# A change to a kernel

A Trainium2 kernel in Tile. Each change is traced through the code before it is run; then its result is given, and at the end why.

## The inputs

From the reference program:

~~~python
D_MODEL = 1024
BATCH = 1
SEQ = 128
DEPTH = 2
DEC_BATCH = 1
DEC_SEQ = 512
PAST_LEN = 128
GRID_W = 64
MIX_WIDTH = D_MODEL
POOL_WIDTH = MIX_WIDTH // 4
POOL_WINDOWS = (2, 4, 8, 16)
POOL_GROUPS = len(POOL_WINDOWS)
POOL_GROUP_DIM = POOL_WIDTH // POOL_GROUPS
CONV_WIDTH = MIX_WIDTH // 4
GQA_WIDTH = MIX_WIDTH // 4
GQA_HEAD_DIM = 64
GQA_HEADS = GQA_WIDTH // GQA_HEAD_DIM
GQA_KV_HEADS = 2
GQA_GROUP = GQA_HEADS // GQA_KV_HEADS
DIFF_WIDTH = MIX_WIDTH - POOL_WIDTH - CONV_WIDTH - GQA_WIDTH
DIFF_HEADS = 4
DIFF_HEAD_DIM = DIFF_WIDTH // DIFF_HEADS // 2
FFN_DIM = 2816
N_MOD = 9
ROPE_THETA = 10000.0
Q_BLOCK = 128
NORM_EPS = 1e-6
MIX_IN = int(sum(IN_SIZES))
IN_SPLITS = [int(v) for v in np.cumsum(IN_SIZES)[:-1]]
kernel_name = "hybrid_pool_conv_gqa_diffattn_dit_step"
~~~

The reference program's inputs, by name, type and shape:

~~~text
x_prompt: float32 [1, 128, 1024]
x_sample: float32 [1, 512, 1024]
cache_gqa_k: float32 [1, 2, 2, 128, 64]
cache_gqa_v: float32 [1, 2, 2, 128, 64]
cache_diff_k: float32 [1, 2, 4, 128, 64]
cache_diff_v: float32 [1, 2, 4, 128, 64]
c: float32 [1, 1024]
c_ctx: float32 [1024]
w_ada: float32 [2, 1024, 9216]
b_ada: float32 [2, 9216]
norm_ffn1: float32 [2, 1024]
norm_mix: float32 [2, 1024]
norm_ffn2: float32 [2, 1024]
w_ffn1_in: float32 [2, 1024, 5632]
w_ffn1_out: float32 [2, 2816, 1024]
w_ffn2_in: float32 [2, 1024, 5632]
w_ffn2_out: float32 [2, 2816, 1024]
w_mix_in: float32 [2, 1024, 2304]
pool_w: float32 [2, 4, 64, 64]
pool_scale: float32 [2, 256]
conv_w: float32 [2, 3, 256]
gqa_q_norm: float32 [2, 64]
gqa_k_norm: float32 [2, 64]
diff_lambda: float32 [2, 4, 32]
diff_subln: float32 [2, 64]
w_mix_out: float32 [2, 1024, 1024]
final_norm: float32 [1024]
~~~

## The kernel

This version passes the check below. Parts that the changes do not touch are left out, as marked.

~~~python
import math
from contextlib import ExitStack
import numpy as np
import concourse.bass as bass
import concourse.tile as tile
from concourse import mybir
from concourse._compat import with_exitstack
F32 = mybir.dt.float32
F32R = mybir.dt.float32r
AF = mybir.ActivationFunctionType
# ... lines 11 to 16 stand in the diff
NL = 512
N = NC + NL
TX = N + 4
FFN = 2816
NP = 22
HP = 11
NMOD = 9
EPS = 1e-6
UW = TX
HN = N // 2
HX = TX // 2
SEGS = ((0, 0, NC), (1, NC, N))
PV_BADA = 0
PV_NORM = PV_BADA + L * 72
# ... lines 31 to 33 left out
PV_QN = PV_CONV + L * 6
PV_KN = PV_QN + L
PV_SUB = PV_KN + L
PV_N = PV_SUB + L
GQA_SWAP = [(i + 16) % 32 for i in range(32)]
DIFF_SWAP = [(i // 16) * 16 + (i + 8) % 16 for i in range(32)]
class Pump:
# ... lines 41 to 44 left out
    def step(self, n=1):
        for _ in range(n):
            if self.q:
                self.q.pop(0)()
@with_exitstack
def hybrid_step(ctx: ExitStack, tc: tile.TileContext, x_in, cc_in, w_ada, pv_in, lam_in, w_fin, w_fout, w_min, w_mout,
                cache_in, ident_in, rope_in, cnt_in, sel_in,
                y_out, ngk, ngv, ndk, ndv):
    nc = tc.nc
# ... lines 54 to 62 stand in the diff
    dp = ctx.enter_context(tc.tile_pool(name="dp", bufs=2, space=bass.MemoryType.DRAM))
    uid = [0]
    def nm(s):
# ... lines 66 to 84 stand in the diff
    def mm(out, lhsT, rhs, start, stop):
        PE.matmul(out, lhsT, rhs, start=start, stop=stop)
    x = [C([128, N], name="x") for _ in range(KT)]
    cc = C([128, KT, 2], name="cc")
    nc.sync.dma_start(cc, cc_in)
    pv = C([128, PV_N], name="pv")
    nc.sync.dma_start(pv, pv_in)
    ident = C([128, 128], name="ident")
    nc.sync.dma_start(ident, ident_in)
# ... lines 94 to 97 left out
    for k in range(KT):
# ... lines 99 to 102 left out
        raw = wp.tile([128, 1024], F32, tag="raw", name=nm("raw"), bufs=3)
        nc.sync.dma_start(raw[:, :n], src)
        return raw
    def load_w(src, n):
        raw = load_raw(src, n)
        hi = wp.tile([128, 1024], F32R, tag="hi", name=nm("hi"), bufs=2)
        lo = wp.tile([128, 1024], F32R, tag="lo", name=nm("lo"), bufs=2)
        S.activation(hi[:, :n], raw[:, :n], AF.Copy)
        V.tensor_tensor(out=lo[:, :n], in0=raw[:, :n], in1=hi[:, :n], op=ALU.subtract)
        return hi, lo
# ... lines 113 to 118 left out
        V.tensor_tensor(out=dst_lo, in0=src, in1=dst_hi, op=ALU.subtract)
# ... lines 120 to 122 left out
    for l in range(L):
        base = l * 128
        pr = T()[:, :64]
        V.tensor_tensor(out=pr[:, 0:32], in0=lv[:, base:base + 32], in1=lv[:, base + 32:base + 64], op=ALU.mult)
        V.tensor_tensor(out=pr[:, 32:64], in0=lv[:, base + 64:base + 96], in1=lv[:, base + 96:base + 128], op=ALU.mult)
        e = sm(2)
        V.tensor_reduce(out=e, in_=pr.rearrange("p (a b) -> p a b", a=2), axis=AX.X, op=ALU.add)
# ... lines 130 to 133 left out
        V.scalar_tensor_tensor(out=lm, in0=e2[:, 1:2], scalar=-init, in1=e2[:, 0:1], op0=ALU.add, op1=ALU.subtract)
# ... lines 135 to 144 left out
        raw = wp.tile([128, 1024], F32, tag="raw", name=nm("raw"), bufs=3)
        nc.sync.dma_start(raw.rearrange("p (k n) -> p k n", k=2), ada_src(l, c, q))
        return raw.rearrange("p (k n) -> p k n", k=2)
    def ada_direct(l, c):
        ps = PH()
        for q in range(4):
            raw = ada_load(l, c, q)
            for k in range(2):
                mm(ps[0:2, :], sc[:, 2 * q + k, :], raw[:, k, :], q == 0 and k == 0, q == 3 and k == 1)
        row = T()
        V.tensor_copy(row[0:2, :512], ps[0:2, :])
        pt = PH()
        for b in range(4):
            PE.transpose(pt[:, 2 * b:2 * b + 2], row[0:2, b * 128:(b + 1) * 128], ident[0:2, 0:2])
        m = C([128, 4, 2], name="mod")
        V.tensor_tensor(out=m, in0=pt[:, 0:8].rearrange("p (b c) -> p b c", b=4), in1=bada(l, c), op=ALU.add)
        mods[l][c] = m
    def ada_steps(l, c):
        acc = []
        def quarter(q):
# ... lines 165 to 171 stand in the diff
                    if q == 0 and k == 0:
                        V.tensor_scalar(out=acc[i], in0=raw[:, k, :], scalar1=s, scalar2=None, op0=ALU.mult)
                    else:
                        V.scalar_tensor_tensor(out=acc[i], in0=raw[:, k, :], scalar=s, in1=acc[i], op0=ALU.mult, op1=ALU.add)
        def fin():
            ps = PH()
            for b in range(4):
                for i in range(2):
                    mm(ps[:, 2 * b + i:2 * b + i + 1], acc[i][:, b * 128:(b + 1) * 128], ones, True, True)
# ... lines 181 to 184 left out
    def scale_tiles(l, sub):
# ... lines 186 to 194 left out
    def gate_tiles(l, sub):
        if sub == 1:
            return [mods[l][2 * (3 * sub + 2) + h] for h in range(2)]
        r = []
        for h in range(2):
            t = C([128, 4, 2], name="gate")
            V.tensor_scalar(out=t, in0=mods[l][2 * (3 * sub + 2) + h], scalar1=0.5, scalar2=None, op0=ALU.mult)
            r.append(t)
        return r
    class Norm:
# ... lines 205 to 218 left out
        def tile(self, d):
            sq = T()
            S.activation(sq[:, :N], x[d], AF.Square)
            if d == 0:
                self.acc = sq
            else:
                n = sq
                G.tensor_tensor(out=n[:, :N], in0=sq[:, :N], in1=self.acc[:, :N], op=ALU.add)
                self.acc = n
            if self.final:
                return
            hi, lo = U(), U()
            for c, a, b in SEGS:
                s = self.scl[d // 4][:, d % 4, c:c + 1]
                S.activation(hi[:, a:b], x[d][:, a:b], AF.Copy, scale=s)
                V.scalar_tensor_tensor(out=lo[:, a:b], in0=x[d][:, a:b], scalar=s, in1=hi[:, a:b],
                                       op0=ALU.mult, op1=ALU.subtract)
            G.tensor_copy(hi[:, N:TX], self.shc[d // 4][:, 0, d % 4, :])
            G.tensor_copy(lo[:, N:TX], self.shc[d // 4][:, 1, d % 4, :])
            self.xp[d] = (hi, lo)
        def stats(self):
            ps = PH()
# ... lines 241 to 252 stand in the diff
    def rsqrt(ps, n, inv):
        t = sm(n)
        V.tensor_scalar(out=t, in0=ps, scalar1=inv, scalar2=EPS, op0=ALU.mult, op1=ALU.add)
        r = sm(n)
        G.tensor_tensor(out=r, in0=t, in1=mhalf[:, :n], op=ALU.pow)
        return r
    def mm3(ps, hn, hi, lo, kn, acts, start=True, stop=True):
        for k in range(kn):
            w0, w1 = hi[:, k * 128:(k + 1) * 128], lo[:, k * 128:(k + 1) * 128]
            ah, al = acts[k]
            for p, (w, a) in enumerate(((w0, ah), (w0, al), (w1, ah))):
                for h in range(2):
                    mm(ps[h][:, :hn], w, a[:, h * hn:(h + 1) * hn],
                       start and k == 0 and p == 0, stop and k == kn - 1 and p == 2)
    def v2(t):
        return t[:, :TX].rearrange("p (a b) -> p a b", a=2)
    def x_update(d, ps, gate):
        g = gate[d // 4]
        for c, h, a, b in ((0, 0, 0, NC), (1, 0, NC, HN), (1, 1, 0, HN)):
            xs = x[d][:, h * HN + a:h * HN + b]
            V.scalar_tensor_tensor(out=xs, in0=ps[h][:, a:b], scalar=g[:, d % 4, c:c + 1], in1=xs,
                                   op0=ALU.mult, op1=ALU.add)
    def ffn(l, sub, norm, nxt, pump, prate):
        wi = w_fin[l * 2 + (0 if sub == 0 else 1)]
        wo = w_fout[l * 2 + (0 if sub == 0 else 1)]
        acts = [None] * NP
        credit = [0.0]
        def tick(v):
            credit[0] += v * prate
            while credit[0] >= 1.0:
# ... lines 283 to 293 stand in the diff
            g, u = ts
            for c, a, b in SEGS:
                S.activation(g[:, a:b], g[:, a:b], AF.Silu, bias=g[:, N + c:N + c + 1])
            for c, a, b in SEGS:
                V.scalar_tensor_tensor(out=u[:, a:b], in0=u[:, a:b], scalar=u[:, N + c:N + c + 1], in1=g[:, a:b],
                                       op0=ALU.add, op1=ALU.mult)
            hi, lo = U(), U()
            split(hi[:, :N], lo[:, :N], u[:, :N])
            acts[i] = (hi, lo)
            tick(2.0)
        def out(h, d, gate, nx):
            ps = PS()
            pieces = ((0, 6), (6, HP))
            for k0, k1 in pieces:
                hi, lo = load_w(wo[d, :, (h * HP + k0) * 128:(h * HP + k1) * 128], (k1 - k0) * 128)
                mm3([ps[:, 0], ps[:, 1]], HN, hi, lo, k1 - k0, acts[h * HP + k0:h * HP + k1], k0 == 0, k1 == HP)
            x_update(d, ps=[ps[:, 0], ps[:, 1]], gate=gate)
# ... lines 311 to 351 stand in the diff
                S.activation(dst[:, off[c]:off[c] + b - a], t[:, a:b], AF.Identity, bias=t[:, N + c:N + c + 1])
        def seg(c, off):
# ... lines 354 to 362 stand in the diff
            biased(u, t, POFF)
            G.tensor_tensor(out=a[:, 1:PW], in0=u[:, 0:PW - 1], in1=u[:, 1:PW], op=ALU.add)
            r = slice(64, 128)
            if j == 0:
                G.tensor_tensor(out=b[r, 2:PW - 1], in0=a[r, 1:PW - 2], in1=a[r, 3:PW], op=ALU.add)
            else:
                G.tensor_tensor(out=b[:, 2:PW - 1], in0=a[:, 1:PW - 2], in1=a[:, 3:PW], op=ALU.add)
                G.tensor_tensor(out=a[:, 4:PW - 3], in0=b[:, 2:PW - 5], in1=b[:, 6:PW - 1], op=ALU.add)
                G.tensor_tensor(out=b[r, 8:PW - 7], in0=a[r, 4:PW - 11], in1=a[r, 12:PW - 3], op=ALU.add)
            p = U(F32)
            for g, (rs, s_) in enumerate(((slice(0, 64), a), (r, b))):
                w = 2 << (2 * j + g)
                for c, s0, s1 in SEGS:
                    S.activation(p[rs, s0:s1], s_[rs, seg(c, POFF)], AF.Copy, scale=1.0 / w)
                    o = POFF[c]
                    for e, (d0, x0) in enumerate(((s0, o), (s1 - 8, o + s1 - s0 - 8))):
                        G.tensor_tensor(out=p[rs, d0:d0 + 8], in0=s_[rs, x0:x0 + 8], in1=cnt[rs, j, e * 8:e * 8 + 8], op=ALU.mult)
            for c, s0, s1 in SEGS:
                G.tensor_tensor(out=p[:, s0:s1], in0=p[:, s0:s1], in1=u[:, seg(c, POFF)], op=ALU.subtract)
            return p
        def pool_second(j, p):
            wh = sp.tile([128, 2, 128], F32R, tag="kc", name=nm("pw"), bufs=2)
            split(wh[:, 0, :], wh[:, 1, :], cache["pw"][:, j * 128:(j + 1) * 128])
            ph, pl = T(F32R), T(F32R)
            split(ph[:, :N], pl[:, :N], p[:, :N])
            yh, yl = U(), U()
            s_ = pv[:, PV_PSC + l * 2 + j:PV_PSC + l * 2 + j + 1]
            for h in range(2):
                ps = PF()
                hs = slice(h * HN, (h + 1) * HN)
                mm(ps[:, :HN], wh[:, 0, :], ph[:, hs], True, False)
                mm(ps[:, :HN], wh[:, 1, :], ph[:, hs], False, False)
                mm(ps[:, :HN], wh[:, 0, :], pl[:, hs], False, True)
                S.activation(yh[:, hs], ps[:, :HN], AF.Copy, scale=s_)
                V.scalar_tensor_tensor(out=yl[:, hs], in0=ps[:, :HN], scalar=s_, in1=yh[:, hs], op0=ALU.mult, op1=ALU.subtract)
            y[j] = (yh, yl)
# ... lines 399 to 409 stand in the diff
            for c, a, b in SEGS:
                V.scalar_tensor_tensor(out=u[:, seg(c, COFF)], in0=tcg[:, a:b], scalar=tcg[:, N + c:N + c + 1], in1=hh[:, a:b],
                                       op0=ALU.add, op1=ALU.mult)
            b0 = PV_CONV + l * 6 + j
            w = [pv[:, b0 + 2 * i:b0 + 2 * i + 1] for i in range(3)]
            v = U(F32)
            S.activation(v[:, 1:CW - 1], u[:, 0:CW - 2], AF.Copy, scale=w[0])
            S.activation(hh[:, 1:CW - 1], u[:, 1:CW - 1], AF.Copy, scale=w[1])
            G.tensor_tensor(out=v[:, 1:CW - 1], in0=v[:, 1:CW - 1], in1=hh[:, 1:CW - 1], op=ALU.add)
# ... lines 419 to 425 stand in the diff
            ys[j] = v
            yield
        def conv_split(j, v):
            yh, yl = U(), U()
# ... lines 430 to 432 left out
        def y_split(j, yt):
            yh, yl = U(), U()
            split(yh[:, :N], yl[:, :N], yt[:, :N])
            y[j] = (yh, yl)
        def ropes(i):
            cs, sn = U(F32), U(F32)
# ... lines 439 to 447 left out
        def cache_values(vc, vts, c0):
            for i in range(2):
                split(vts[i][:, c0:c0 + 64], vts[i][:, c0 + 64:c0 + 128], vc[:, i * 64:(i + 1) * 64])
        def values(t, out_dram, vts, vctx, l0):
            nc.sync.dma_start(out_dram, t[:, :NC])
            pa, pb = PH(), PH()
            for jt in range(5):
                dst = pa[:, jt * 128:(jt + 1) * 128] if jt < 4 else pb[:, 0:128]
                PE.transpose(dst, t[:, NC * ((jt + 1) % 5):NC * ((jt + 1) % 5) + 128], ident)
            for i in range(2):
                dv = vts[i][:, l0:l0 + 512].rearrange("p (j w) -> p j w", j=4)
                src = pa.rearrange("p (j w) -> p j w", j=4)[:, :, i * 64:(i + 1) * 64]
                split(dv[:, :, 0:64], dv[:, :, 64:128], src)
                split(vctx[i][:, 0:64], vctx[i][:, 64:128], pb[:, i * 64:(i + 1) * 64])
        def vctx_tiles():
            return [sp.tile([128, 128], F32R, tag="vc", name=nm("vc"), bufs=6) for _ in range(2)]
# ... lines 464 to 474 stand in the diff
                for i, (q, k) in enumerate(prods):
                    mm(s[:, h, :HN], q, k[:, h * HN:(h + 1) * HN], i == 0, i == len(prods) - 1)
            m = sm(1)
            V.tensor_reduce(out=m, in_=s[:, :, :HN], axis=AX.XY, op=ALU.max, negate=True)
            if nscale is not None:
# ... lines 480 to 486 stand in the diff
            V.reciprocal(r, z)
            return e, r
        def pv_half(es, vt, yt, base, hq):
            o = PH()
            todo = []
            def flush():
                for c, i, p, a in todo.pop(0):
                    mm(o[:, :256], vt[:, c * 128:(c + 1) * 128], a[:, i * 256:(i + 1) * 256],
                       c == 0 and p == 0, c == 4 and p == 1)
            for c0, cn in ((0, 2), (2, 2), (4, 1)):
                pt = PH()
                for i in range(cn):
                    for qi in range(2):
                        PE.transpose(pt[:, i * 256 + qi * 128:i * 256 + qi * 128 + 128],
                                     es[qi][:, (c0 + i) * 128:(c0 + i + 1) * 128], ident)
                hi, lo = PT(), PT()
                split(hi[:, :cn * 256], lo[:, :cn * 256], pt[:, :cn * 256])
                if todo:
                    flush()
                todo.append([(c0 + i, i, p, a) for i in range(cn) for p, a in enumerate((hi, lo))])
            flush()
            ob = 64 - base
            t2 = sp.tile([128, 256], F32, tag="c2", name=nm("c2"), bufs=2)
            S.activation(t2[base:base + 64, :], o[ob:ob + 64, :256], AF.Copy)
            q0 = NC + hq * 256
            V.tensor_tensor(out=yt[base:base + 64, q0:q0 + 256], in0=o[base:base + 64, :256], in1=t2[base:base + 64, :], op=ALU.add)
        def ctx_pv(es, vctx, yt, bases):
            n = len(es)
            pt = PH()
            for h in range(n):
                PE.transpose(pt[:, h * 128:(h + 1) * 128], es[h], ident)
            hi, lo = PT(), PT()
            split(hi[:, :n * 128], lo[:, :n * 128], pt[:, :n * 128])
            o = PH()
            for h in range(n):
                hs = slice(h * 128, (h + 1) * 128)
                mm(o[:, hs], vctx[h], hi[:, hs], True, False)
                mm(o[:, hs], vctx[h], lo[:, hs], False, True)
            for h, base in enumerate(bases):
                hs = slice(h * 128, (h + 1) * 128)
                ob = 64 - base
                t2 = sp.tile([128, 256], F32, tag="c2", name=nm("c2"), bufs=2)
                S.activation(t2[base:base + 64, :128], o[ob:ob + 64, hs], AF.Copy)
                V.tensor_tensor(out=yt[base:base + 64, 0:NC], in0=o[base:base + 64, hs], in1=t2[base:base + 64, :128], op=ALU.add)
        gvts = [U() for _ in range(2)]
        cache_values(cache["gv"], gvts, 0)
        gkh, gkl = U(), U()
# ... lines 534 to 562 stand in the diff
            V.tensor_scalar(out=bq, in0=t0[:, N:N + 2], scalar1=qn, scalar2=None, op0=ALU.mult)
            sq = T()
            for c, a, b in SEGS:
# ... lines 566 to 571 stand in the diff
            r8 = sp.tile([128, 10], F32, tag="rq8", name=nm("rq8"), bufs=2)
            V.tensor_scalar(out=r8, in0=r, scalar1=0.125, scalar2=None, op0=ALU.mult)
# ... lines 574 to 583 stand in the diff
            for e in range(2):
                q0, q1 = U(), U()
                S.activation(q0[:, :N], gq[j][:, :N], AF.Copy, scale=sel[:, e:e + 1])
                V.scalar_tensor_tensor(out=q1[:, :N], in0=gq[j][:, :N], scalar=sel[:, e:e + 1], in1=q0[:, :N],
                                       op0=ALU.mult, op1=ALU.subtract)
                Q.append((q0, q1))
            gq[j] = None
            yt = U(F32)
            s = PH()
            for e in range(2):
                q0, q1 = Q[e]
                for i, (a, k) in enumerate(((q0, 0), (q0, 1), (q1, 0))):
                    mm(s[:, e * 128:(e + 1) * 128], a[:, 0:NC], kx[:, k, :], i == 0, i == 2)
# ... lines 597 to 603 stand in the diff
            V.reciprocal(r, z)
# ... lines 605 to 612 stand in the diff
                    es = []
                    for qi in range(2):
# ... lines 615 to 625 stand in the diff
        dvts = [None, None]
        dvcx = [None, None]
        dq, dk, dy = [None] * 2, [None] * 2, [None] * 2
        def bc(dst, src):
            nc.sync.dma_start(dst, src.bitcast(F32).unsqueeze(1).to_broadcast([128, 2, src.shape[-1]]))
        def diff_prep(j):
            if dropes[0] is None:
                dropes[0] = ropes(1)
            dvts[j] = [U() for _ in range(2)]
            cache_values(cache["dv"][:, j * 128:(j + 1) * 128], dvts[j], 512)
            dvcx[j] = vctx_tiles()
            kch = sp.tile([128, 2, 128], F32R, tag="kc", name=nm("kc"), bufs=2)
            split(kch[:, 0, :], kch[:, 1, :], cache["dk"][:, j * 128:(j + 1) * 128])
            kd = dk[j] = dp.tile([128, 4, 768], F32, tag="kd", name=nm("kd"))
# ... lines 640 to 646 stand in the diff
            rope(kf, *dropes[0], DIFF_SWAP)
            kh, kl = T(F32R), T(F32R)
            split(kh[:, :N], kl[:, :N], kf[:, :N])
# ... lines 650 to 656 stand in the diff
            for c, a, b in SEGS:
                S.activation(t[:, a:b], t[:, a:b], AF.Identity, bias=bq[:, c:c + 1], scale=sc_)
            rope(t, *dropes[0], DIFF_SWAP)
            qh, ql = T(F32R), T(F32R)
            split(qh[:, :N], ql[:, :N], t[:, :N])
            qv = qd.rearrange("p (a b) t -> p a b t", b=2)
# ... lines 663 to 671 stand in the diff
            r = []
            for c in range(2):
# ... lines 674 to 680 stand in the diff
        def diff_head(hd, st, yt):
            j, h = hd // 2, hd % 2
            s = PH()
            for c, (q, k) in enumerate(st):
# ... lines 685 to 691 stand in the diff
            V.reciprocal(r, z)
# ... lines 693 to 700 stand in the diff
                    qs = slice(NC + (2 * hq + qi) * 128, NC + (2 * hq + qi + 1) * 128)
                    (e0, r0), (e1, r1) = [soft_unit(((q[:, qs], k[:, NC:]),), 1.0, None) for q, k in st]
                    r2 = sm(1)
                    V.tensor_tensor(out=r2, in0=r1, in1=lam[l], op=ALU.mult)
                    S.activation(e0[:, :N], e0[:, :N], AF.Copy, scale=r0)
# ... lines 706 to 712 stand in the diff
            S.activation(sq[:, :N], yt[:, :N], AF.Square)
# ... lines 714 to 734 stand in the diff
            if nx is None:
                ps = [PF(), PF()]
            else:
                p = PS()
                ps = [p[:, 0], p[:, 1]]
            mm3(ps, HN, hi, lo, k1 - k0, y[k0:k1])
            x_update(d, ps, gate)
            if nx is not None:
                nx.tile(d)
        def weave(main, fill, n, m):
            i = done = 0
            for _ in main:
                i += 1
                while done < min(m, i * m // n):
                    next(fill, None)
# ... lines 750 to 770 stand in the diff
                y_split(4 + j, gy[j])
                yield
# ... lines 773 to 784 stand in the diff
        t = C([128, 1], name="subc")
        V.tensor_scalar(out=t, in0=pv[:, PV_SUB + l:PV_SUB + l + 1], scalar1=1.0 - (0.8 - 0.6 * math.exp(-0.3 * l)),
                        scalar2=None, op0=ALU.mult)
        subc.append(t)
    for c in (2, 3, 0, 1):
        ada_direct(0, c)
    pump = Pump()
# ... lines 792 to 798 stand in the diff
    ada_all(0, (4, 5, 8, 9, 6, 7, 10, 11, 14, 15, 12, 13))
    cache = load_cache(0)
    nx = ffn(0, 0, nx, lambda: Norm(0, 1), pump, 0.8)
    pump.step(1000)
    nx = mix(0, nx, lambda: Norm(0, 2), cache)
# ... lines 804 to 806 left out
    nx = ffn(0, 2, nx, lambda: (pump.step(8), Norm(1, 0))[1], pump, 0.8)
    pump.step(1000)
    ada_all(1, (10, 11, 14, 15, 12, 13, 16, 17))
    nx = ffn(1, 0, nx, lambda: Norm(1, 1), pump, 0.55)
# ... lines 811 to 816 stand in the diff
                               op0=ALU.mult, op1=ALU.mult)
        nc.sync.dma_start(y_out[:, d, :], o[:, :N])
def _tables():
    rope = np.zeros((2, 2, 128, NL), np.float32)
    row = np.repeat(np.arange(NL // 64), 64).astype(np.float32)
    col = np.tile(np.arange(64), NL // 64).astype(np.float32)
    for i, dim in enumerate((64, 32)):
        q = dim // 4
        inv = (np.float32(1.0) / (np.float32(10000.0) ** (np.arange(q, dtype=np.float32) / np.float32(q)))).astype(np.float32)
        ar = (row[None, :] * inv[:, None]).astype(np.float32)
        ac = (col[None, :] * inv[:, None]).astype(np.float32)
        ang = np.concatenate([ar, ar, ac, ac], 0)
        sgn = np.repeat(np.array([-1, 1, -1, 1], np.float32), q)[:, None]
# ... lines 830 to 840 left out
    return dict(ident=np.eye(128, dtype=np.float32), rope=rope, cnt=cnt, sel=sel)
def _layout(i):
# ... lines 843 to 846 left out
    pv = np.zeros((128, PV_N), f)
    def put(o, a):
        pv[:, o:o + a.shape[1]] = a
    def cols(a):
# ... lines 851 to 864 left out
    wm = i["w_mix_in"]
    q0 = 8 * 128
    wm = np.concatenate([wm[:, :, :q0]] + [wm[:, :, q0 + 64 * h:q0 + 64 * h + 64] for h in (0, 2, 1, 3)] + [wm[:, :, q0 + 256:]], 2)
    wo = i["w_mix_out"]
    wo = np.concatenate([wo[:, :512]] + [wo[:, 512 + 64 * h:576 + 64 * h] for h in (0, 2, 1, 3)] + [wo[:, 768:]], 1)
# ... lines 870 to 873 left out
    r = dict(
# ... lines 875 to 877 left out
        pv=pv,
# ... lines 879 to 881 left out
        w_min=wm.reshape(L, KT, 128, 18, 128).transpose(0, 3, 2, 1, 4).reshape(L, 18, 128, 1024),
# ... lines 883 to 894 left out
def kernel(**inputs):
# ... lines 896 to 899 left out
    for name, a in _layout(inputs).items():
        arrays[f"in_{name}_dram"] = a
        args.append(nc.dram_tensor(f"in_{name}_dram", a.shape, mybir.dt.from_np(a.dtype), kind="ExternalInput").ap())
    for i, shape in enumerate(_OUTS):
        args.append(nc.dram_tensor(f"out_{i}_dram", shape, F32, kind="ExternalOutput").ap())
# ... lines 905 to 913 left out
~~~

## The check

Each version is built for the chip and then run in the instruction-level simulator with its race detector on. The run must end, and the outputs must be finite and agree with the reference within bounds. A version can fail by a data race, a semaphore race, a deadlock, NaN or inf, wrong values, a read of memory that it has not written, or a refusal by the build. The simulator fills memory that was never written with NaN and refuses most reads of bytes that still belong to an earlier tile. Tile gives a tile its slot at its first write; tiles of one tag take their slots in the order in which the code first writes them, while other ready work may be reordered; a deadlock over slots is found when the kernel is built. The race detector takes semaphore waits and drains, with what follows from them, as order. Queue order serves between TensorE's matmuls and transposes, except in the row-tile case below; on another engine it does not order a compute instruction's write after an earlier compute instruction's read, whatever the distance. It also counts as data races, when nothing orders them, two engines on one PSUM bank and 32-partition quadrant, reads included; two matmuls from different row tiles of one tiling mode into one bank and quadrant; and two Pool instructions in which different Q7 cores both read or both write the same 16 partitions, the cores being counted from each operand's start partition. A wait on an engine's compute instruction covers its earlier compute instructions. Most reads of SBUF or PSUM bytes last written under another tensor's name are refused, padding included.

## Change 1, to the kernel above

~~~diff
--- before.py
+++ after.py
@@ -11,6 +11,8 @@
 ALU = mybir.AluOpType
 AX = mybir.AxisListType
 L = 2
+NMAIN = 47
+NFILL = 38
 D = 1024
 KT = 8
 NC = 128
@@ -54,9 +56,9 @@
     V, S, G, PE = nc.vector, nc.scalar, nc.gpsimd, nc.tensor
     const = ctx.enter_context(tc.tile_pool(name="const", bufs=1))
     wp = ctx.enter_context(tc.tile_pool(name="wp", bufs=2))
-    up = ctx.enter_context(tc.tile_pool(name="up", bufs=40))
-    tp = ctx.enter_context(tc.tile_pool(name="tp", bufs=6))
-    sp = ctx.enter_context(tc.tile_pool(name="sp", bufs=24))
+    up = ctx.enter_context(tc.tile_pool(name="up", bufs=38))
+    tp = ctx.enter_context(tc.tile_pool(name="tp", bufs=5))
+    sp = ctx.enter_context(tc.tile_pool(name="sp", bufs=32))
     psS = ctx.enter_context(tc.tile_pool(name="psS", bufs=2, space=bass.MemoryType.PSUM))
     psH = ctx.enter_context(tc.tile_pool(name="psH", bufs=2, space=bass.MemoryType.PSUM))
     psF = ctx.enter_context(tc.tile_pool(name="psF", bufs=2, space=bass.MemoryType.PSUM))
@@ -66,19 +68,21 @@
         uid[0] += 1
         return f"{s}_{uid[0]}"
     def U(dt=F32R):
-        return up.tile([128, UW], dt, tag="U", name=nm("u"))
+        return up.tile([128, UW], dt, tag="U", name=nm("u%d" % __import__("sys")._getframe(1).f_lineno))
     def T(dt=F32):
-        return tp.tile([128, UW], dt, tag="t", name=nm("t"))
+        return tp.tile([128, UW], dt, tag="t", name=nm("t%d" % __import__("sys")._getframe(1).f_lineno))
+    def E(dt=F32):
+        return tp.tile([128, N], dt, tag="e", name=nm("e"), bufs=5)
     def PT():
-        return up.tile([128, 512], F32R, tag="P", name=nm("p"), bufs=5)
+        return up.tile([128, 512], F32R, tag="P", name=nm("p"), bufs=4)
     def sm(cols=8, dt=F32):
-        return sp.tile([128, cols], dt, tag="s", name=nm("s"))
+        return sp.tile([128, cols], dt, tag="s", name=nm("s%d" % __import__("sys")._getframe(1).f_lineno))
     def PS():
-        return psS.tile([128, 2, 512], F32, tag="S", name=nm("S"))
+        return psS.tile([128, 2, 512], F32, tag="S", name=nm("S%d" % __import__("sys")._getframe(1).f_lineno))
     def PH():
-        return psH.tile([128, 512], F32, tag="H", name=nm("H"))
+        return psH.tile([128, 512], F32, tag="H", name=nm("H%d" % __import__("sys")._getframe(1).f_lineno))
     def PF():
-        return psF.tile([128, 512], F32, tag="F", name=nm("F"))
+        return psF.tile([128, 512], F32, tag="F", name=nm("F%d" % __import__("sys")._getframe(1).f_lineno))
     def C(shape, dt=F32, name="c"):
         n = nm(name)
         return const.tile(shape, dt, tag=n, name=n)
@@ -165,7 +169,7 @@
             raw = ada_load(l, c, q)
             if q == 0:
                 for i in range(2):
-                    acc.append(up.tile([128, 512], F32, tag="P", name=nm("acc"), bufs=5))
+                    acc.append(up.tile([128, 512], F32, tag="P", name=nm("acc"), bufs=4))
             for k in range(2):
                 for i in range(2):
                     s = sc[:, 2 * q + k, i:i + 1]
@@ -241,12 +245,13 @@
             for j in range(5):
                 mm(ps[:, j:j + 1], self.acc[:, j * 128:(j + 1) * 128], ones, True, True)
             r = rsqrt(ps[:, 0:5], 5, 1.0 / D)
-            pr = PS().rearrange("p a b -> p (a b)")
+            pa, pb = PH(), PH()
             for j in range(5):
-                PE.transpose(pr[:, j * 128:(j + 1) * 128], r[:, j:j + 1].to_broadcast([128, 128]), ident)
+                PE.transpose(pa[:, j * 128:(j + 1) * 128] if j < 4 else pb[:, :128], r[:, j:j + 1].to_broadcast([128, 128]), ident)
             R = tp.tile([128, TX], F32, tag="R", name=nm("R"), bufs=1)
             G.memset(R[:, N:TX], 1.0)
-            S.activation(R[:, :N], pr[:, :N], AF.Copy)
+            S.activation(R[:, :512], pa, AF.Copy)
+            S.activation(R[:, 512:N], pb[:, :128], AF.Copy)
             self.R = R
     mhalf = C([128, 32], name="mhalf")
     G.memset(mhalf, -0.5)
@@ -283,11 +288,16 @@
                 pump.step()
                 credit[0] -= 1.0
         def pair(i):
-            ts = []
+            pss = []
             for gu in range(2):
                 hi, lo = load_w(wi[i, gu], 1024)
                 ps = PS()
                 mm3([ps[:, 0], ps[:, 1]], HX, hi, lo, KT, norm.xp)
+                pss.append(ps)
+            if i == 0:
+                norm.stats()
+            ts = []
+            for ps in pss:
                 t = T()
                 V.tensor_tensor(out=v2(t), in0=ps[:, :, :HX], in1=v2(norm.R), op=ALU.mult)
                 ts.append(t)
@@ -311,41 +321,46 @@
             if nx is not None:
                 nx.tile(d)
             tick(1.4)
-        for i in range(HP + 1):
+        for i in range(HP):
             pair(i)
         gate = gate_tiles(l, sub)
         for d in range(KT):
             out(0, d, gate, None)
-        for i in range(HP + 1, NP):
+        for i in range(HP, NP):
             pair(i)
         nx = nxt()
         for d in range(KT):
             out(1, d, gate, nx)
-        nx.stats()
         return nx
     def load_cache(l):
         t = sp.tile([128, 1024], F32, tag="cache", name=nm("cache"), bufs=1)
         nc.sync.dma_start(t, cache_in[l])
         return dict(gk=t[:, 0:128], dk=t[:, 128:384], gv=t[:, 384:512], dv=t[:, 512:768], pw=t[:, 768:1024])
     def mix(l, norm, nxt, cache):
-        R = norm.R
         y = [None] * KT
-        def proj(m, wide=False):
+        def wide(m):
+            hi, lo = load_w(w_min[l, m], 1024)
+            ps = PS()
+            mm3([ps[:, 0], ps[:, 1]], HX, hi, lo, KT, norm.xp)
+            return ps
+        def evac(ps):
+            t = T()
+            V.tensor_tensor(out=v2(t), in0=ps[:, :, :HX], in1=v2(norm.R), op=ALU.mult)
+            return t
+        def proj(m):
             hi, lo = load_w(w_min[l, m], 1024)
             t = T()
-            if wide:
-                ps = PS()
-                mm3([ps[:, 0], ps[:, 1]], HX, hi, lo, KT, norm.xp)
-                V.tensor_tensor(out=v2(t), in0=ps[:, :, :HX], in1=v2(R), op=ALU.mult)
-                return t
             for h in range(2):
+                hs = slice(h * HX, (h + 1) * HX)
                 ps = PF()
                 for k in range(KT):
                     w0, w1 = hi[:, k * 128:(k + 1) * 128], lo[:, k * 128:(k + 1) * 128]
                     ah, al = norm.xp[k]
                     for p, (w, a) in enumerate(((w0, ah), (w0, al), (w1, ah))):
-                        mm(ps[:, :HX], w, a[:, h * HX:(h + 1) * HX], k == 0 and p == 0, k == KT - 1 and p == 2)
-                V.tensor_tensor(out=t[:, h * HX:(h + 1) * HX], in0=ps[:, :HX], in1=R[:, h * HX:(h + 1) * HX], op=ALU.mult)
+                        mm(ps[:, :HX], w, a[:, hs], k == 0 and p == 0, k == KT - 1 and p == 2)
+                V.tensor_tensor(out=t[:, hs], in0=ps[:, :HX], in1=norm.R[:, hs], op=ALU.mult)
+                if h == 0:
+                    yield
             return t
         def biased(dst, t, off=(0, NC)):
             for c, a, b in SEGS:
@@ -354,9 +369,9 @@
             return slice(off[c], off[c] + (NC, NL)[c])
         POFF = (8, 8 + NC + 8)
         PW = 8 + NC + 8 + NL + 8
-        def pool_first(j):
-            t = proj(j, True)
-            u, a, b = [sp.tile([128, 768], F32, tag="KS", name=nm("pl"), bufs=4) for _ in range(3)]
+        def pool_first(j, ps):
+            t = evac(ps)
+            u, a, b = [sp.tile([128, 768], F32, tag="KS", name=nm("pl"), bufs=3) for _ in range(3)]
             G.memset(u[:, 0:8], 0.0)
             G.memset(u[:, 8 + NC:16 + NC], 0.0)
             G.memset(u[:, PW - 8:PW], 0.0)
@@ -399,11 +414,11 @@
         COFF = (1, 2 + NC)
         CW = NC + NL + 3
         def conv_tile(j, ys):
-            th = proj(2 + j)
+            th = yield from proj(2 + j)
             hh = T()
             biased(hh, th)
             yield
-            tcg = proj(6 + j)
+            tcg = yield from proj(6 + j)
             u = th
             for e in (0, 1 + NC, CW - 1):
                 G.memset(u[:, e:e + 1], 0.0)
@@ -419,7 +434,7 @@
             S.activation(tcg[:, 1:CW - 1], u[:, 2:CW], AF.Copy, scale=w[2])
             G.tensor_tensor(out=v[:, 1:CW - 1], in0=v[:, 1:CW - 1], in1=tcg[:, 1:CW - 1], op=ALU.add)
             yield
-            tb = proj(4 + j)
+            tb = yield from proj(4 + j)
             for c, a, b in SEGS:
                 V.scalar_tensor_tensor(out=v[:, seg(c, COFF)], in0=tb[:, a:b], scalar=tb[:, N + c:N + c + 1], in1=v[:, seg(c, COFF)],
                                        op0=ALU.add, op1=ALU.mult)
@@ -464,11 +479,15 @@
         def head_ssq(sq, ps):
             for jt in range(5):
                 mm(ps[:, 2 * jt:2 * jt + 2], sq[:, jt * 128:(jt + 1) * 128], sel, True, True)
-        def spread(r, pr):
+        def spread(r, z, g):
             w = T()
             S.activation(w[:, :N].rearrange("p (a b) -> p a b", b=64), r.unsqueeze(2).to_broadcast([128, 10, 64]), AF.Copy)
-            for jt in range(5):
-                PE.transpose(pr[:, jt * 128:(jt + 1) * 128], w[:, jt * 128:(jt + 1) * 128], ident)
+            for c0, n in ((0, 4), (4, 1)):
+                pr = PH()
+                for i in range(n):
+                    PE.transpose(pr[:, i * 128:(i + 1) * 128], w[:, (c0 + i) * 128:(c0 + i + 1) * 128], ident)
+                zs = z[:, c0 * 128:(c0 + n) * 128]
+                V.scalar_tensor_tensor(out=zs, in0=zs, scalar=g, in1=pr[:, :n * 128], op0=ALU.mult, op1=ALU.mult)
         def soft_unit(prods, scale, nscale):
             s = PS()
             for h in range(2):
@@ -480,7 +499,7 @@
                 m2 = sm(1)
                 V.tensor_tensor(out=m2, in0=m, in1=nscale, op=ALU.mult)
                 m = m2
-            e = T()
+            e = E()
             z = sm(1)
             S.activation(e[:, :N].rearrange("p (a b) -> p a b", a=2), s[:, :, :HN], AF.Exp, bias=m, scale=scale, accum_out=z)
             r = sm(1)
@@ -534,29 +553,29 @@
         split(gkh[:, 0:128], gkl[:, 0:128], cache["gk"])
         gropes = ropes(0)
         gq = [None, None]
+        behind = []
         rq8 = [None, None]
         kx = sp.tile([128, 2, 128], F32R, tag="kc", name=nm("kx"), bufs=2)
         gvcx = vctx_tiles()
         gy = [None, None]
-        def gqa_k():
-            t = proj(10, True)
+        def gqa_k(ps):
+            t = evac(ps)
             kf = T()
             biased(kf, t)
             sq = T()
             S.activation(sq[:, :N], kf[:, :N], AF.Square)
+            yield
             ps = PH()
             head_ssq(sq, ps)
             rk = rsqrt(ps[:, 0:10], 10, 1.0 / 64)
-            pr = PS().rearrange("p a b -> p (a b)")
-            spread(rk, pr)
-            V.scalar_tensor_tensor(out=kf[:, :N], in0=kf[:, :N], scalar=pv[:, PV_KN + l:PV_KN + l + 1], in1=pr[:, :N],
-                                   op0=ALU.mult, op1=ALU.mult)
+            yield
+            spread(rk, kf, pv[:, PV_KN + l:PV_KN + l + 1])
             nc.sync.dma_start(ngk[l], kf[:, :NC])
             rope(kf, *gropes, GQA_SWAP)
             split(gkh[:, 128:640], gkl[:, 128:640], kf[:, NC:N])
             split(kx[:, 0, :], kx[:, 1, :], kf[:, :NC])
-        def gqa_q(j):
-            t0 = proj(8 + j, True)
+        def gqa_q(j, ps):
+            t0 = evac(ps)
             t = U(F32)
             qn = pv[:, PV_QN + l:PV_QN + l + 1]
             bq = sm(2)
@@ -566,6 +585,7 @@
                 S.activation(sq[:, a:b], t0[:, a:b], AF.Square, bias=t0[:, N + c:N + c + 1])
             for c, a, b in SEGS:
                 S.activation(t[:, a:b], t0[:, a:b], AF.Identity, bias=bq[:, c:c + 1], scale=qn)
+            yield
             ps = PH()
             head_ssq(sq, ps)
             r = rsqrt(ps[:, 0:10], 10, 1.0 / 64)
@@ -574,10 +594,11 @@
             rq8[j] = r8
             rope(t, *gropes, GQA_SWAP)
             gq[j] = t
-        def gqa_v():
-            t = proj(11, True)
+        def gqa_v(ps):
+            t = evac(ps)
             vf = T()
             biased(vf, t)
+            yield
             values(vf, ngv[l], gvts, gvcx, 128)
         def gqa_attend(j):
             Q = []
@@ -597,7 +618,7 @@
             m, nb, z, r = sm(2), sm(2), sm(2), sm(2)
             V.tensor_reduce(out=m, in_=s[:, :256].rearrange("p (h k) -> p h k", h=2), axis=AX.X, op=ALU.max, negate=True)
             V.tensor_tensor(out=nb, in0=m, in1=rq8[j][:, 0:2], op=ALU.mult)
-            ex = T()
+            ex = E()
             for e in range(2):
                 es = slice(e * 128, (e + 1) * 128)
                 S.activation(ex[:, es], s[:, es], AF.Exp, bias=nb[:, e:e + 1], scale=rq8[j][:, e:e + 1], accum_out=z[:, e:e + 1])
@@ -605,8 +626,8 @@
             for e in range(2):
                 es = slice(e * 128, (e + 1) * 128)
                 V.tensor_scalar(out=ex[:, es], in0=ex[:, es], scalar1=r[:, e:e + 1], scalar2=None, op0=ALU.mult)
-            yield
-            ctx_pv([ex[:, 0:128], ex[:, 128:256]], gvcx, yt, (0, 64))
+            behind.append(lambda: ctx_pv([ex[:, 0:128], ex[:, 128:256]], gvcx, yt, (0, 64)))
+            yield
             for e in range(2):
                 q0, q1 = Q[e]
                 for hq in range(2):
@@ -615,11 +636,12 @@
                         qt = 2 * hq + qi
                         qs = slice(NC + qt * 128, NC + (qt + 1) * 128)
                         sc_ = rq8[j][:, 2 * (qt + 1) + e:2 * (qt + 1) + e + 1]
-                        ex, r = soft_unit(((q0[:, qs], gkh), (q0[:, qs], gkl), (q1[:, qs], gkh)), sc_, sc_)
-                        S.activation(ex[:, :N], ex[:, :N], AF.Copy, scale=r)
-                        es.append(ex)
-                        yield
-                    pv_half(es, gvts[e], yt, 64 * e, hq)
+                        ex_, r = soft_unit(((q0[:, qs], gkh), (q0[:, qs], gkl), (q1[:, qs], gkh)), sc_, sc_)
+                        S.activation(ex_[:, :N], ex_[:, :N], AF.Copy, scale=r)
+                        es.append(ex_)
+                    yield
+                    behind.pop(0)()
+                    behind.append(lambda es=es, e=e, hq=hq: pv_half(es, gvts[e], yt, 64 * e, hq))
                     yield
             gy[j] = yt
         dropes = [None]
@@ -640,7 +662,7 @@
             qd = dq[j] = dp.tile([128, 4, N], F32, tag="qd", name=nm("qd"))
             for i in range(2):
                 bc(kd[:, 2 * i:2 * i + 2, N:768], kch[:, i])
-            t = proj(14 + j)
+            t = yield from proj(14 + j)
             kf = T()
             biased(kf, t)
             nc.sync.dma_start(ndk[l, j], kf[:, :NC])
@@ -650,7 +672,7 @@
             for i, a in enumerate((kh, kl)):
                 bc(kd[:, 2 * i:2 * i + 2, 0:N], a[:, :N])
             yield
-            t = proj(12 + j)
+            t = yield from proj(12 + j)
             sc_ = 32.0 ** -0.5
             bq = sm(2)
             V.tensor_scalar(out=bq, in0=t[:, N:N + 2], scalar1=sc_, scalar2=None, op0=ALU.mult)
@@ -663,9 +685,10 @@
             for i, a in enumerate((qh, ql)):
                 bc(qv[:, :, i, :], a[:, :N])
             yield
-            t = proj(16 + j)
+            t = yield from proj(16 + j)
             vf = T()
             biased(vf, t)
+            yield
             values(vf, ndv[l, j], dvts[j], dvcx[j], 0)
             yield
         def diff_load(hd):
@@ -674,7 +697,7 @@
                 m = 2 * (hd % 2) + c
                 q = U()
                 cp(q[:, :N], dq[hd // 2][32 * m:32 * m + 32].rearrange("p r t -> r p t"))
-                k = sp.tile([128, 768], F32R, tag="KS", name=nm("KS"), bufs=4)
+                k = sp.tile([128, 768], F32R, tag="KS", name=nm("KS"), bufs=3)
                 cp(k, dk[hd // 2][32 * m:32 * m + 32].rearrange("p r t -> r p t"))
                 r.append((q, k))
             return r
@@ -685,7 +708,7 @@
                 mm(s[:, c * 128:(c + 1) * 128], q[:, 0:NC], k[:, 0:NC], True, True)
             nb, z, r, r2 = sm(2), sm(2), sm(2), sm(1)
             V.tensor_reduce(out=nb, in_=s[:, :256].rearrange("p (h k) -> p h k", h=2), axis=AX.X, op=ALU.max, negate=True)
-            e = T()
+            e = E()
             for c in range(2):
                 cs_ = slice(c * 128, (c + 1) * 128)
                 S.activation(e[:, cs_], s[:, cs_], AF.Exp, bias=nb[:, c:c + 1], accum_out=z[:, c:c + 1])
@@ -693,8 +716,8 @@
             V.tensor_tensor(out=r2, in0=r[:, 1:2], in1=lam[l], op=ALU.mult)
             V.tensor_scalar(out=e[:, 0:128], in0=e[:, 0:128], scalar1=r[:, 0:1], scalar2=None, op0=ALU.mult)
             V.scalar_tensor_tensor(out=e[:, 0:128], in0=e[:, 128:256], scalar=r2, in1=e[:, 0:128], op0=ALU.mult, op1=ALU.add)
-            yield
-            ctx_pv([e[:, 0:128]], [dvcx[j][h]], yt, (64 * h,))
+            behind.append(lambda: ctx_pv([e[:, 0:128]], [dvcx[j][h]], yt, (64 * h,)))
+            yield
             for hq in range(2):
                 es = []
                 for qi in range(2):
@@ -706,7 +729,8 @@
                     V.scalar_tensor_tensor(out=e0[:, :N], in0=e1[:, :N], scalar=r2, in1=e0[:, :N], op0=ALU.mult, op1=ALU.add)
                     es.append(e0)
                     yield
-                pv_half(es, dvts[j][h], yt, 64 * h, hq)
+                behind.pop(0)()
+                behind.append(lambda es=es, hq=hq: pv_half(es, dvts[j][h], yt, 64 * h, hq))
                 yield
         def diff_norm(j, yt):
             sq = T()
@@ -714,21 +738,23 @@
             ps = PH()
             head_ssq(sq, ps)
             r = rsqrt(ps[:, 0:10], 10, 1.0 / 64)
-            pr = PS().rearrange("p a b -> p (a b)")
-            spread(r, pr)
-            V.scalar_tensor_tensor(out=yt[:, :N], in0=yt[:, :N], scalar=subc[l], in1=pr[:, :N], op0=ALU.mult, op1=ALU.mult)
+            spread(r, yt, subc[l])
             y_split(6 + j, yt)
         def diff_all():
-            loads = [diff_load(0), diff_load(1)]
+            loads = [diff_load(0)]
+            yts = []
             for hd in range(4):
                 if hd % 2 == 0:
-                    yt = U(F32)
-                yield from diff_head(hd, loads[hd], yt)
-                if hd < 2:
-                    loads.append(diff_load(hd + 2))
-                if hd % 2:
-                    diff_norm(hd // 2, yt)
+                    yts.append(U(F32))
+                if hd < 3:
+                    loads.append(diff_load(hd + 1))
+                for i, _ in enumerate(diff_head(hd, loads[hd], yts[-1])):
+                    if hd == 2 and i == 3:
+                        diff_norm(0, yts[0])
                     yield
+            behind.pop(0)()
+            diff_norm(1, yts[1])
+            yield
         gate = gate_tiles(l, 1)
         def mix_out(d, k0, k1, nx):
             hi, lo = load_w(w_mout[l, d, :, k0 * 128:k1 * 128], (k1 - k0) * 128)
@@ -750,21 +776,32 @@
                     done += 1
             for _ in fill:
                 pass
-        gqa_k()
-        gqa_q(0)
-        gqa_q(1)
-        gqa_v()
-        pools = [pool_first(j) for j in range(2)]
+        def drain(*gens):
+            for g_ in gens:
+                next(g_, None)
+        p = wide(10)
+        norm.stats()
+        ck = gqa_k(p)
+        drain(ck)
+        cq0 = gqa_q(0, wide(8))
+        drain(cq0, ck)
+        cq1 = gqa_q(1, wide(9))
+        drain(cq1, ck, cq0)
+        cv = gqa_v(wide(11))
+        drain(cv, cq1)
+        pools = [pool_first(0, wide(0))]
+        drain(cv, ck, cq0, cq1)
+        pools.append(pool_first(1, wide(1)))
         convs = [None, None]
-        def attend():
+        def main():
             for j in range(2):
                 yield from gqa_attend(j)
-        def projs():
+            yield from diff_all()
+        def fill():
+            for j in range(2):
+                yield from diff_prep(j)
             for j in range(2):
                 yield from conv_tile(j, convs)
-            for j in range(2):
-                yield from diff_prep(j)
-        def outs():
             for j in range(2):
                 pool_second(j, pools[j])
                 conv_split(j, convs[j])
@@ -773,12 +810,10 @@
             for d in range(KT):
                 mix_out(d, 0, 6, None)
                 yield
-        weave(attend(), projs(), 26, 12)
-        weave(diff_all(), outs(), 30, 10)
+        weave(main(), fill(), NMAIN, NFILL)
         nx = nxt()
         for d in range(KT):
             mix_out(d, 6, 8, nx)
-        nx.stats()
         return nx
     subc = []
     for l in range(L):
@@ -792,7 +827,6 @@
     nx = Norm(0, 0)
     for d in range(KT):
         nx.tile(d)
-    nx.stats()
     def ada_all(l, cs):
         for c in cs:
             pump.add(ada_steps(l, c))
@@ -811,6 +845,7 @@
     pump.step(1000)
     nx = mix(1, nx, lambda: Norm(1, 2), cache)
     nx = ffn(1, 2, nx, lambda: Norm(1, None), pump, 0.0)
+    nx.stats()
     for d in range(KT):
         o = T()
         V.scalar_tensor_tensor(out=o[:, :N], in0=x[d], scalar=pv[:, PV_FIN + d:PV_FIN + d + 1], in1=nx.R[:, :N],
~~~

### Trace

1. Hunks in order:
 - NMAIN=47 and NFILL=38 are added.
 - Slot counts: U 40→38, T 6→5, `s` 24→32, P 5→4, KS 4→3. A new tag `e` has 5 slots of `[128, N]`.
 - Tile names gain line numbers.
 - `Norm.stats` uses two H tiles in place of one S tile. Calls to it move into `pair(0)`, `mix` and the tail.
 - FFN pairs split at HP, and both matmul groups come before both evacuations.
 - `wide`/`evac`/generator `proj` replace the old `proj`.
 - `spread` uses H tiles and does the multiply itself.
 - The gqa functions become generators. PV work is deferred into the list `behind`.
 - `diff_all` loads one head ahead and moves `diff_norm`. One weave replaces two.

2. Space. Per partition: `e` adds 5·640·4=12800. Removed are U 2·644·4=5152, T 2576, P 2048 and KS 3072. Eight `s` slots are small. Net growth is near 1 KiB, and the total cannot be formed because some allocations are left out. PSUM: S, H and F keep 2 tiles each (4+2+2 banks), which fills the 8.

3. Is `norm.R` written before it is read? In `pair(0)`, `norm.stats()` precedes `in1=v2(norm.R)`. In `mix`, `p = wide(10)` reads only `norm.xp`, then `norm.stats()` runs before any `evac`. The final `nx.stats()` precedes `nx.R`. The write `R[:, :512]` from `pa` plus `R[:, 512:N]` from `pb` covers 640. In `pair`, two S tiles are live when `stats` needs H only, so S does not block it. Closed.

4. FFN range: `range(HP)` gives acts 0..10, exactly what `out(0, ...)` reads through `h * HP + k1` = 11. The second range is 11..21. All 22 are written.

5. Do the closures bind the right objects? In `gqa_attend` the ctx lambda holds `ex`, and the units now use `ex_`, so it is not rebound. `es`, `e` and `hq` are default arguments. In `diff_head`, `e` is distinct from `e0`, `e1`. Closed.

6. Yields of main: gqa 1+4·2=9, twice 18; diff head 1+2·(2+1)=7, four times 28; one at the end. The sum is 47 = NMAIN.

7. Is every entry of `behind` run? Each `gqa_attend` appends 1 (ctx) plus 4 (pv) and pops 4. Each `diff_head` appends 1+2 and pops 2. Trips:
 - gqa 0 starts empty and ends `[p11]`.
 - gqa 1 starts with `[p11, ctx]` and ends `[p10, p11]`.
 - Call head n's ctx cn. Head 0 gets `[p10, p11, c0]`, pops p10 and p11, and ends `[c0, a0, a1]`.
 - Head 1 adds c1, pops c0 after hq 0 and a0 after hq 1, and ends `[a1, c1, b0, b1]`.
 - Head 2 pops a1 and c1; head 3 pops b0 and b1. What remains is `[c2, d0, d1, c3, f0, f1]`.
 - `behind.pop(0)()` at the end runs c2 only.
 Appended 22, run 17. Five are never run.

8. Consequence for data. At `hd == 2 and i == 3` only a1 has just been popped, so c1, b0 and b1 have not run. Head 1's rows 64–127 of `yts[0]` are written by nobody when `diff_norm(0, yts[0])` executes `S.activation(sq[:, :N], yt[:, :N], AF.Square)`. `yts[1]` gets only c2's piece (base 0, columns 0:NC) before `diff_norm(1, yts[1])`. Those are reads of bytes this tile never wrote. That would be a failure at run time, if the build ends.

9. Does the build end? The growing queue also holds `e` tiles, of which there are 5. Each pv entry holds 2, each ctx entry 1. Other ready work may move ahead, so each pv must be tested for whether it can run early. Take head 1, hq 0, with c0 and a0 allowed to run as early as possible. Live `e` tiles are a1's 2, c1's 1, b0's first `e0` 1 (its `e1` was freed by the combine), then the second `e0`: 5. The second `e1` needs a sixth slot. It must come from a1, c1 or b0 being read. b0's tiles wait for the unit itself, and c1's H tiles come after a1's in code. So a1 has to finish reading its tiles.

10. Can a1 run early? In code, a1 is popped inside head 2, after head 2's `s = PH()` and its matmuls. H tiles are first written in code order, so `s` of head 2 must take its slot before a1's first `pt`. Its matmuls need both `k` tiles of head 2. KS has 3 slots, first written in the order head 0 (2), head 1 (2), head 2 (2). With head 0's freed, head 1's pair plus head 2's first `k` fill all three. Head 2's second `k` waits for one of head 1's, which `soft_unit(((q[:, qs], k[:, NC:]),), ...)` reads until head 1's hq 1.

11. Could `s` hold just one slot while a1 passes through the other? The first matmul (c=0) can write `s`. `s` is not released, since `V.tensor_reduce` reads both halves. a1 then has one H slot: `pt` for chunks 0–1, split, free; `pt` for chunks 2–3, split, free; then `flush()` first-writes `o`, which takes the slot and keeps it until chunk 4's matmuls. The third `pt` (chunk 4), which transposes `es[qi]`, finds both H slots held by `s` and `o`. a1's `e` tiles therefore stay unread in part and unreleased.

12. The cycle: head 1's next Exp waits for an `e` slot; that waits for a1's third `pt`; that waits for `s` of head 2; that waits for head 2's second `k`; that waits for head 1's remaining units, behind the Exp. Reordering does not break it, because each link is a slot order or a data dependency. H tiles from the woven fill only add links.

13. Remaining places: `spread` takes H tiles in turn and frees each by its multiply. `pool_first` uses exactly three KS tiles, freed when the pool ends. Neither has a cycle in the printed lines. Some lines of `rope` and `cp` are left out.

14. Weighing: two faults come from the same count in `behind`. The unwritten reads of step 8 appear only when the simulator runs. The slot cycle of steps 9–12 is met while the kernel is built, on every schedule that keeps tag order. The forecast is a slot deadlock reported at build; failing that, a read of unwritten `yts` bytes.

Verdict before the run: it deadlocks (chance of passing: 3 in 100).

### Result

The version deadlocked.

~~~text
DeadlockException: Deadlock detected!
Tile KS_1052_6932 (needed by I-6933, InstDMACopy from kernel.py::118) is waiting for a slot of tag 'KS' of pool 'sp' (bufs=3); all of that tag's slots are held by KS_1050_6928, KS_954_6538, KS_956_6542.
Tile R_1949_13121 (needed by I-13122, InstMemset from kernel.py::252) is waiting for a slot of tag 'R' of pool 'tp' (bufs=1); all of that tag's slots are held by R_1441_8557.
Tile S492_1103_7114 (needed by I-7115, InstMatmult from kernel.py::90) is waiting for a slot of tag 'S' of pool 'psS' (bufs=2); all of that tag's slots are held by S492_1080_7016, S492_1098_7104.
Tile e_1082_7021 (needed by I-7023, InstActivation from kernel.py::504) is waiting for a slot of tag 'e' of pool 'tp' (bufs=5); all of that tag's slots are held by e_1010_6746, e_1023_6807, e_1058_6942, e_1066_6987, e_1077_7011.
Tile H516_1201_7446 (needed by I-7447, InstMatmult from kernel.py::519) is waiting for a slot of tag 'H' of pool 'psH' (bufs=2); all of that tag's slots are held by H509_1194_7423, H706_1143_7270.
Tile hi_1386_8232 (needed by I-8234, InstActivation from kernel.py::114) is waiting for a slot of tag 'hi' of pool 'wp' (bufs=2); all of that tag's slots are held by hi_1372_8167, hi_1379_8199.
Tile raw_1406_8329 (needed by I-8330, InstDMACopy from kernel.py::108) is waiting for a slot of tag 'raw' of pool 'wp' (bufs=3); all of that tag's slots are held by raw_1385_8230, raw_1392_8263, raw_1399_8296.
If the tiles on a line above must be live at the same time, raise bufs= for their tag or give some of them another tag.
  line 940, in kernel: with tile.TileContext(nc) as tc:
~~~

## Trying a fix

Steps 7 and 9 to 12 found this. `H706_1143_7270` is head 2's `s`, `H509_1194_7423` the `o`, `H516_1201_7446` the third `pt`; `e_1082_7021` is the sixth `e`. A repair must pop once per ctx append; more slots would leave five entries unrun.

~~~diff
--- before.py
+++ after.py
@@ -627,4 +627,6 @@
                 es = slice(e * 128, (e + 1) * 128)
                 V.tensor_scalar(out=ex[:, es], in0=ex[:, es], scalar1=r[:, e:e + 1], scalar2=None, op0=ALU.mult)
+            if behind:
+                behind.pop(0)()
             behind.append(lambda: ctx_pv([ex[:, 0:128], ex[:, 128:256]], gvcx, yt, (0, 64)))
             yield
@@ -717,4 +719,5 @@
             V.tensor_scalar(out=e[:, 0:128], in0=e[:, 0:128], scalar1=r[:, 0:1], scalar2=None, op0=ALU.mult)
             V.scalar_tensor_tensor(out=e[:, 0:128], in0=e[:, 128:256], scalar=r2, in1=e[:, 0:128], op0=ALU.mult, op1=ALU.add)
+            behind.pop(0)()
             behind.append(lambda: ctx_pv([e[:, 0:128]], [dvcx[j][h]], yt, (64 * h,)))
             yield
~~~

Five more pops, one in gqa 1 and four in the diff heads, make 22 run of 22 appended. One entry stays behind, so live `e` tiles peak at 2 + 3 = 5, exactly the slots. Both `diff_norm` calls then find every row written. Yields stay at 47, and no tile is added. Remaining risk: five T slots in `rope`, whose lines are partly left out, and the three KS slots, which need loads to wait for the preceding head. Chance of passing: 80 in 100.

The patched version passed the check.

The run passed: build, values and race check hold with both hunks together, neither tested alone; the patched version was not run on a chip. The patch cures the fault, keeps `pv_half` deferred by one entry and gives up only the growing lag. One phrase is false: "A repair must pop once per ctx append". Gqa 0's append finds `behind` empty, so six appends need five pops. The passing run shows no other fault.

## Why change 1 failed

The rule is the stated one: tiles of one tag are first written in the order of the code. A closure popped late therefore takes its tiles behind those of the code that was written before the pop, while the tiles it has yet to read stay held. In the kernel before the change `pv_half` ran directly after its `es`, so no backlog could form. The patched version keeps a backlog of one entry.

On a chip. The build stops while the instructions are being ordered, so no program exists and nothing reaches a chip.

The trace in hindsight. Steps 9 to 12 decided it, resting on step 7's count, and the build bears them out. Recounts hold: 47 yields; 22 closures appended, 17 run, 5 left. One figure does not follow from the printed sizes: step 2's net growth "near 1 KiB". Its removals sum to 5152 + 2576 + 2048 + 3072 = 12848 bytes against 12800 added, so only the eight `s` slots grow the total. At the widest printed `sm`, 10 columns or 40 bytes, that is 320 − 48 = 272 bytes before padding. The verdict did not rest on it. Step 8's reads of unwritten `yts` rows were not reached, so not run; the patched version lacks them, since each head and each gqa call after the first now pops as many as it appends and the last pop empties the list. It passed with three `KS` slots, so the wait of step 10 for head 2's second `k` is harmless once the earlier closure no longer stands behind head 2's `s`. Step 13 noted that parts of `rope` and `cp` are left out; the verdict did not need them.

To carry over. When work is deferred into a queue, count appends against pops per trip. Then check whether a slot that a late entry needs in order to run comes, in code order, behind a tile of the same tag that itself waits for what the entry still holds.
